# A change to a kernel

A Trainium2 kernel in raw Bass. Each change is traced through the code before it is run; then its result is given, and at the end why.

## The inputs

From the reference program:

~~~python
D_MODEL = 2048
BATCH = 1
SEQ = 512
DEPTH = 1
DEC_BATCH = 8
DEC_SEQ = 8
PAST_LEN = 2048
PAGE_SIZE = 128
HEAD_DIM_A = 64
N_HEADS_A = D_MODEL // 128
N_KV_A = N_HEADS_A // 4
GROUP_A = N_HEADS_A // N_KV_A
WINDOW = 128
ATTN_BLOCK = 128
N_HEADS_R = 8
DK_R = D_MODEL // (4 * N_HEADS_R)
DV_R = 2 * DK_R
RET_CHUNK = 128
PEER_HEADS = 8
N_KEYS = 128
N_EXPERTS = N_KEYS * N_KEYS
PEER_TOPK = 16
D_KEY = 256
D_KEY_HALF = D_KEY // 2
PEER_BLOCK = 128
PLE_DIM = 256
ROPE_THETA = 10000.0
EPS = 1e-6
NEG_INF = -1e30
IN_SIZES = (N_HEADS_A * HEAD_DIM_A, N_KV_A * HEAD_DIM_A, N_KV_A * HEAD_DIM_A,
            N_HEADS_R * DK_R, N_HEADS_R * DK_R, N_HEADS_R * DV_R, N_HEADS_R * DV_R,
            D_MODEL, D_MODEL)
IN_COLS = sum(IN_SIZES)
kernel_name = "hybrid_swa_retention_peer_step"
_drawn_inputs = setup_inputs
def setup_inputs(seed: int = 0) -> dict:
    key = jax.random.key(seed)
    ks = jax.random.split(key, 24)
    f = jnp.float32
    nrm = lambda k, shape, s=1.0: jax.random.normal(k, shape, f) * s
    gain = lambda k, shape: 1.0 + 0.02 * jax.random.normal(k, shape, f)
    return {
        "x_prompt": nrm(ks[0], (BATCH, SEQ, D_MODEL)),
        "x_sample": nrm(ks[1], (DEC_BATCH, DEC_SEQ, D_MODEL)),
        "cache_k_win": nrm(ks[2], (DEPTH, DEC_BATCH, WINDOW, N_KV_A, HEAD_DIM_A)),
        "cache_v_win": nrm(ks[3], (DEPTH, DEC_BATCH, WINDOW, N_KV_A, HEAD_DIM_A)),
        "state_ret": nrm(ks[4], (DEPTH, DEC_BATCH, N_HEADS_R, DK_R, DV_R)),
        "p_prompt": nrm(ks[5], (DEPTH, BATCH, SEQ, PLE_DIM)),
        "p_sample": nrm(ks[6], (DEPTH, DEC_BATCH, DEC_SEQ, PLE_DIM)),
        "ln1": gain(ks[7], (DEPTH, D_MODEL)),
        "w_in": nrm(ks[8], (DEPTH, D_MODEL, IN_COLS), D_MODEL ** -0.5),
        "attn_sinks": nrm(ks[9], (DEPTH, N_HEADS_A), 0.5),
        "ln_ret": gain(ks[10], (DEPTH, N_HEADS_R * DV_R)),
        "w_branch_attn": nrm(ks[11], (DEPTH, N_HEADS_A * HEAD_DIM_A, D_MODEL), (N_HEADS_A * HEAD_DIM_A) ** -0.5),
        "w_branch_ret": nrm(ks[12], (DEPTH, N_HEADS_R * DV_R, D_MODEL), (N_HEADS_R * DV_R) ** -0.5),
        "w_out": nrm(ks[13], (DEPTH, D_MODEL, D_MODEL), D_MODEL ** -0.5),
        "ln2": gain(ks[14], (DEPTH, D_MODEL)),
        "w_peer_query": nrm(ks[15], (DEPTH, D_MODEL, PEER_HEADS * D_KEY), D_MODEL ** -0.5),
        "peer_sub_keys": nrm(ks[16], (DEPTH, 2, N_KEYS, D_KEY_HALF), D_KEY_HALF ** -0.5),
        "peer_u": nrm(ks[17], (DEPTH, N_EXPERTS, D_MODEL), D_MODEL ** -0.5),
        "peer_v": nrm(ks[18], (DEPTH, N_EXPERTS, D_MODEL), PEER_HEADS ** -0.5),
        "ln_ple": gain(ks[19], (DEPTH, D_MODEL)),
        "w_ple_gate": nrm(ks[20], (DEPTH, D_MODEL, D_MODEL), D_MODEL ** -0.5),
        "w_ple_proj": nrm(ks[21], (DEPTH, PLE_DIM, D_MODEL), PLE_DIM ** -0.5),
        "ln_final": gain(ks[22], (D_MODEL,)),
    }
def setup_inputs(seed=0):
    import zlib
    import numpy as np
    out = dict(_drawn_inputs(seed))
    spreads = {}
    factors = {'attn_sinks': 31.979, 'ln_ret': 11.412, 'ln_ple': 200.0, 'ln_final': 22.543, 'ln2': 9.599}
    for name, (base, spread) in spreads.items():
        noise = np.random.default_rng([zlib.crc32(name.encode()), seed]).standard_normal(out[name].shape)
        drawn = base * np.exp(spread * noise) if base else spread * noise
        out[name] = __import__('jax').numpy.asarray(drawn.astype(out[name].dtype))
    for name, factor in factors.items():
        out[name] = (out[name] * factor).astype(out[name].dtype)
    return out
~~~

## The kernel

This version passes the check below. Parts that the changes do not touch are left out, as marked.

~~~python
from contextlib import ExitStack, contextmanager
import numpy as np
import concourse.bass as bass
from concourse import mybir
F32 = mybir.dt.float32
F32R = mybir.dt.float32r
U32 = mybir.dt.uint32
ALU = mybir.AluOpType
ACT = mybir.ActivationFunctionType
AX = mybir.AxisListType
P = 128
D = 2048
KD = D // P
NP_TOK, NB_S, NS_S = 512, 8, 8
T = NP_TOK + NB_S * NS_S
TH = T // 2
# ... lines 17 to 19 left out
HR, DKR, DVR = 8, 64, 128
PH, NK, TOPK = 8, 128, 16
PAST = 2048
EPS = 1e-6
QA, KA, VA, QR, KR, VR = 0, 8, 10, 12, 16, 20
N_FEAT = 28
GR, GA, GB = 0, 8, 24
N_SPILL = 40
B_IN = 0
B_BR = B_IN + (N_FEAT + N_SPILL) * 2
B_O = B_BR + KD * 2
B_Q = B_O + KD * 2
B_U = B_Q + KD * 2
NCHUNK = NK
GRP = 4
NG = NCHUNK // GRP
GT = 48
# ... lines 37 to 43 stand in the diff
N_BLOCKS = B_PG + 36
A_IN, A_BR = 0, N_FEAT
A_O = A_BR + 2 * KD
A_Q = A_O + KD
# ... lines 48 to 52 left out
class Chain:
    def __init__(self, eng, sem):
        self.eng, self.sem, self.n, self.loops = eng, sem, 0, []
    def did(self, ins):
        ins.then_inc(self.sem, 1)
        self.n += 1
    def wait(self, back=0):
        v = self.n - back
        for reg, per in self.loops:
            v = reg * per + v
        self.eng.wait_ge(self.sem, v)
    @contextmanager
    def loop(self, count, per):
        with self.eng.Fori(0, count) as i:
            start = self.n
            self.loops.append((i, per))
            yield i
            self.loops.pop()
            assert self.n - start == per, (self.n - start, per)
        self.n = start + per * count
def at_step(base, loops, scale=1):
    v = base
    for reg, per in loops:
        v = reg * (per * scale) + v
    return v
def halves(ap):
    return ap.rearrange("p (a b) -> p a b", a=2)
def build(nc, d, o):
    ctx = ExitStack()
    with ctx:
        base = (nc.sbuf_base + 63) // 64 * 64
        limit = base + nc.sbuf_bytes_remaining - 64
        def at(name, shape, dt, offset):
# ... lines 86 to 90 left out
        def run(start, *items):
            out = []
            for name, shape, dt in items:
                out.append(at(name, shape, dt, start))
                size = 4
                for s in shape[1:]:
                    size *= s
                start += (size + 31) // 32 * 32
            return out, start
        TB = T * 4
        (raw, whi, wlo), e = run(0, ("w_raw", [P, 2, 8, P], F32), ("w_hi", [P, 2, 8, P], F32R),
                                 ("w_lo", [P, 2, 8, P], F32R))
        (ones, ident, swap, iota, lns, ln_ret, sink_q, nsink_q, sink_r, nsink_r, sub_k, cdec, rms_m, rstd), e = run(
            e, ("ones", [P, P], F32), ("ident", [P, P], F32), ("swap", [P, P], F32), ("iota", [P, P], F32),
            ("lns", [P, 4, KD], F32), ("ln_ret_c", [P, HR], F32), ("sink_q", [P, 8, 2], F32),
            ("nsink_q", [P, 8, 2], F32), ("sink_r", [P, 1], F32), ("nsink_r", [P, 1], F32),
            ("sub_k", [P, 2, NK], F32), ("cdec", [P, 2, 4], F32), ("rms_m", [P, T], F32), ("rstd", [P, T], F32))
        gsp = at("gsp", [P, 2, T], F32, e - 2 * TB)
        rA = e
        rX = rA
        rM = rA + KD * TB
        rH = rA + 38 * TB
        rZ = rH + 32 * TB
# ... lines 114 to 120 stand in the diff
        (pT, att, s_prompt, qx, rot_c, rot_s, qs), _ = run(
            rA + (N_FEAT + 2) * TB, ("pT", [P, 2, 4, P], F32), ("att", [P, 2, 2, P], F32),
            ("s_prompt", [P, 4, P], F32), ("qx", [P, 2, P], F32), ("rot_c", [P, T], F32), ("rot_s", [P, T], F32), ("qs", [P, NB_S, 2, 4 * NS_S], F32))
        (v_tok, k_tok, vr_tok, o_a, o_r), _ = run(
            rH, ("v_tok", [P, TT, 256], F32), ("k_tok", [P, TT, HR, DKR], F32), ("vr_tok", [P, TT, HR, DVR], F32),
            ("o_a", [P, 8, T], F32), ("o_r", [P, HR, T], F32))
        (ck, cv, mask_p, mask_c, mask_n, cross, kdec, mkd, sm, mx, sums, esink, den), _ = run(
            rZ, ("ck", [P, 2, 2, P], F32), ("cv", [P, 2, 256], F32), ("mask_p", [P, 256], F32),
            ("mask_c", [P, P], F32), ("mask_n", [P, NB_S, 64], F32), ("cross", [P, 4, 192], F32),
            ("kdec", [P, HR], F32), ("mkd", [P, HR, NB_S], F32), ("sm", [P, 2, 2, 256], F32),
            ("mx", [P, 2, 4], F32), ("sums", [P, 2, 2], F32), ("esink", [P, 2, 2], F32), ("den", [P, 2, 4], F32))
# ... lines 132 to 138 stand in the diff
        (br_t,), _ = run(rZ, ("br_t", [P, 3, T], F32))
        (qf, work, tv, ti, wv, wi, comb, hot, bv, bi, bab, bf, gij, gmx), _ = run(
            rM, ("qf", [P, 2, T], F32), ("work", [P, TT, NK], F32), ("tv", [P, TT, 16, TOPK], F32),
            ("ti", [P, TT, 16, TOPK], F32), ("wv", [P, TT, TOPK], F32), ("wi", [P, TT, TOPK], U32),
            ("comb", [P, PH, 256], F32), ("hot", [P, P, TOPK], F32), ("bv", [P, TT, PH, TOPK], F32), ("bi", [P, P], U32),
# ... lines 144 to 150 stand in the diff
                                        ("g_in", [P, 2, NGT, 2, GT], F32), ("gl", [P, 2, T], F32))
        (af,), _ = run(rZ, ("af", [P, 2, T], F32))
        (p_hi, p_lo, proj, sg), _ = run(rM, ("p_hi", [P, 2, T], F32R), ("p_lo", [P, 2, T], F32R),
                                        ("proj", [P, KD, T], F32), ("sg", [P, 2, T], F32))
        p_raw = at("p_raw", [P, 2, T], F32, rZ + 4 * TB)
        PS = ctx.enter_context(nc.psum_tensor("PS", [P, 8, 512], F32))
        def ring_a(t):
# ... lines 158 to 166 stand in the diff
            oab m_done sc_mm sc_f ft_x ft_e ft_g tr_g trf_g oh g_mm g_ev gl a_rdy pas asp0 asp1 gl0 gl1""".split()
        S = {n: ctx.enter_context(nc.semaphore("s_" + n)) for n in names}
        s_raw = [S["raw0"], S["raw1"]]
        s_hi, s_lo, s_used, s_free_a, s_free_b = S["hi"], S["lo"], S["used"], S["free_a"], S["free_b"]
        block = ctx.enter_context(nc.Block())
        @block.sync
        def _(sp):
            def loads(b0, b1):
                with sp.Fori(0, (b1 - b0) // 2) as i:
                    for u in range(2):
                        sp.wait_ge(s_lo, i * 2 + (b0 + u - 1))
# ... lines 178 to 182 left out
            for n in range(KD // 2):
                sp.wait_ge(S["h_done"], 3 * KD + 2 * n + 2)
# ... lines 185 to 189 left out
            for u in range(2):
                sp.wait_ge(S[f"spill{u}"], 16 * (N_SPILL // 2))
                sp.wait_ge(S[f"gput{u}"], 16 * (NGT // 2))
                sp.wait_ge(S["s0a" if u == 0 else "s0b"], 64)
                sp.wait_ge(S[f"asp{u}"], 16 * (PRE // 2))
# ... lines 195 to 201 stand in the diff
                pool.dma_start(dst[:], d[name]).then_inc(const, 16)
            pool.dma_start(o["kc"], d["cache_k"][:, NS_S:]).then_inc(out, 16)
            pool.dma_start(o["vc"], d["cache_v"][:, NS_S:]).then_inc(out, 16)
            with pool.Fori(0, N_SPILL // 2) as i:
                for u in range(2):
                    pool.wait_ge(s_free_b, i * 2 + (u + 1))
                    pool.dma_start(d["spill"][i * 2 + u], spill[:, u]).then_inc(S[f"spill{u}"], 16)
            pool.wait_ge(s_used, B_BR)
            for dst, name in ((cos_t, "cos"), (sin_t, "sin"), (mask_p, "mask_p"), (mask_c, "mask_c"),
                              (mask_n, "mask_n"), (cross, "cross"), (kdec, "kdec"), (mkd, "mkd")):
                pool.dma_start(dst[:], d[name]).then_inc(tab, 16)
# ... lines 213 to 215 left out
            pool.wait_ge(S["rope"], 10)
# ... lines 217 to 231 left out
                sem = S["s0a" if t % 2 == 0 else "s0b"]
# ... lines 233 to 236 left out
            for u in range(2):
                pool.wait_ge(S[f"spill{u}"], 16 * (N_SPILL // 2))
            pool.wait_ge(S["gn_dd"], 1)
            for h in range(HR):
                if h >= 2:
                    pool.wait_ge(S["gn_done"], h - 1)
                pool.dma_start(gn_g[:, h % 2], d["spill"][GR + h]).then_inc(S[f"gn{h % 2}"], 16)
            pool.wait_ge(S["oab"], 8)
# ... lines 245 to 248 left out
            with pool.Fori(1, KD // 2) as i:
                for u in range(2):
                    pool.wait_ge(S["m_done"], i * 2 + (u - 1))
                    for r in range(2):
# ... lines 253 to 259 stand in the diff
                                        ).then_inc(s_lo, 1)
            def put(t, loops=()):
                bl, tl = [(r, 4) for r in loops], [(r, 2) for r in loops]
                split(B_U + 2 * t + 2, bl)
                split(B_U + 2 * t + 3, bl)
                pool.wait_ge(s_free_b, at_step(N_SPILL + t + 1, tl))
                pool.dma_start(d["asp"][at_step(t, tl)], gsp[:, t % 2]).then_inc(S[f"asp{t % 2}"], 16)
# ... lines 267 to 304 left out
            pool.wait_ge(s_used, B_PG)
            pool.dma_start(p_raw[:], d["pT"]).then_inc(S["p"], 16)
        @block.scalar
        def _(act):
            def split(b, loops=()):
                act.wait_ge(s_raw[b % 2], at_step(16 * (b // 2 + 1), loops, 8))
                if b >= 2:
                    act.wait_ge(s_used, at_step(b - 1, loops))
                nc.scalar.activation(whi[:, b % 2], raw[:, b % 2], ACT.Copy).then_inc(s_hi, 1)
            def norm(r):
                with act.Fori(0, KD // 2) as i:
# ... lines 316 to 327 stand in the diff
            def spilled(n, t0, func):
                def one(t, loops=()):
                    b = 2 * (N_FEAT + t)
                    split(b + 2, [(r, 4) for r in loops])
                    split(b + 3, [(r, 4) for r in loops])
                    if t >= 2:
                        act.wait_ge(S[f"spill{t % 2}"], at_step(16 * (t // 2), [(r, 1) for r in loops], 16))
                    nc.scalar.activation(halves(spill[:, t % 2]), ring_b(t), func).then_inc(s_free_b, 1)
# ... lines 336 to 379 left out
            def copy_pts(b):
# ... lines 381 to 385 left out
                nc.scalar.activation(pT[:, b % 2, 0], PS[:, 4 + b % 2, 0:P], ACT.Copy).then_inc(S["bs_tc"], 1)
# ... lines 387 to 393 left out
            for n in range(16):
                c, t = n // 4, n % 4
                act.wait_ge(S["rt_o"], n + 1)
                nc.scalar.activation(o_r[:, 2 * t:2 * t + 2, c * P:(c + 1) * P], PS[:, 2:4, 0:P],
                                     ACT.Copy).then_inc(S["ro_c"], 1)
            for t in range(4):
# ... lines 400 to 412 stand in the diff
                    split(b0 + 1, [*loops, (j, 2)])
            weights(B_BR + 2, (B_Q - B_BR) // 2)
            act.wait_ge(s_free_a, A_Q)
            norm(1)
            weights(B_Q + 2, (B_U - B_Q) // 2)
            def gelu_out(t, loops=()):
                if t >= 2:
                    act.wait_ge(S[f"asp{t % 2}"], at_step(16 * (t // 2), loops, 16))
                nc.scalar.activation(halves(gsp[:, t % 2]), ring_b(t), ACT.Gelu).then_inc(s_free_b, 1)
            def plain(t, loops=()):
                bl = [(r, 4) for r in loops]
# ... lines 424 to 437 left out
            def beside(s, loops=()):
                t = PRE_A + s
                bl, ul = [(r, 4) for r in loops], [(r, 24) for r in loops]
# ... lines 441 to 459 left out
            def chunks(b0, t0, loops=()):
                with act.Fori(0, GRP // 2) as j:
                    for u in range(2):
                        bl = [*[(r, 16 * n) for r, n in loops], (j, 4)]
# ... lines 464 to 482 left out
            for n in (KD - 2, KD - 1):
# ... lines 484 to 486 left out
                act.wait_ge(s_used, B_PG + 4 + 2 * n + 2)
                act.wait_ge(S["pas"], n + 1)
                nc.scalar.activation(halves(sg[:, n % 2]), ring_b(n), ACT.Sigmoid).then_inc(s_free_b, 1)
# ... lines 490 to 492 left out
        def _(dve):
            ch = Chain(dve, S["chain"])
            v = nc.vector
            def split(b, loops=()):
                dve.wait_ge(s_hi, at_step(b + 1, loops))
                v.tensor_tensor(wlo[:, b % 2], raw[:, b % 2], whi[:, b % 2].bitcast(F32), ALU.subtract
                                ).then_inc(s_lo, 1)
            def hi_lo(src, hi, lo):
# ... lines 501 to 507 stand in the diff
                ch.wait()
                ch.did(v.tensor_tensor(rms_m[:], rms_m[:], rstd[:], ALU.mult))
                ch.wait()
                ch.did(v.tensor_scalar(rms_m[:], rms_m[:], -0.5, 1.5, ALU.mult, ALU.add))
                ch.wait()
                ch.did(v.tensor_tensor(rstd[:], rstd[:], rms_m[:], ALU.mult))
                ch.wait()
            def norm(r, split_too):
                dve.wait_ge(S["sqm"], KD * (r + 1) + 2)
                v.tensor_scalar(halves(rms_m[:]), PS[:, 4:6, 0:TH], 1.0 / D, EPS, ALU.mult, ALU.add
                                ).then_inc(S["ms"], 1)
# ... lines 519 to 531 stand in the diff
                            v.scalar_tensor_tensor(x[:, i * 2 + u], x[:, i * 2 + u], lns[:, r, bass.ds(i * 2 + u, 1)],
                                                   rstd[:], ALU.mult, ALU.mult).then_inc(S["h_done"], 1)
            def weights(b0, n, loops=()):
                with dve.Fori(0, n) as j:
# ... lines 536 to 544 stand in the diff
                    split(2 * u + 3, [(i, 4)])
                    v.tensor_copy(halves(feat[:, i * 2 + u]), ring_a(u)).then_inc(s_free_a, 1)
            weights(2 * N_FEAT + 2, N_SPILL)
            dve.wait_ge(s_free_a, N_FEAT)
            dve.wait_ge(S["tab"], 16 * 8)
            ROPE = list(range(QA, KA + 2)) + list(range(QR, KR + 4))
            for r, f in enumerate(ROPE):
                s = DKR ** -0.5 if f >= KR else 1.0
                ch.did(v.scalar_tensor_tensor(rot_c[:], feat[:, f], s, cos_t[:], ALU.mult, ALU.mult))
                dve.wait_ge(S["rot"], r + 1)
                v.scalar_tensor_tensor(halves(rot_s[:]), PS[:, 2 * (r % 2):2 * (r % 2) + 2, 0:TH], s,
                                       halves(sin_t[:]), ALU.mult, ALU.mult).then_inc(S["rotf"], 1)
                ch.wait()
                dve.wait_ge(S["rotf"], r + 1)
                v.tensor_tensor(feat[:, f], rot_c[:], rot_s[:], ALU.add).then_inc(S["rope"], 1)
# ... lines 560 to 563 left out
                v.tensor_copy(v_tok[0:n, tt], PS[0:n, 4, 0:256]).then_inc(S["trf_a"], 1)
# ... lines 565 to 570 left out
                    v.tensor_copy(k_tok[0:n, tt], src).then_inc(S["trf_k"], 1)
# ... lines 572 to 649 left out
            for n in range(16):
# ... lines 651 to 662 left out
                else:
# ... lines 664 to 667 left out
                    dst = o_r[:, 2 * t:2 * t + 2, cols]
                    v.tensor_tensor(dst, dst, PS[:, 4:6, 0:P], ALU.add).then_inc(S["rt_of"], 1)
            for t in range(4):
# ... lines 671 to 687 left out
                dst = o_r[:, 2 * t:2 * t + 2, NP_TOK:T]
                v.tensor_tensor(dst, dst, PS[:, 4:6, 0:64], ALU.add).then_inc(S["st_of"], 1)
                dve.wait_ge(S["s0a" if t % 2 == 0 else "s0b"], 16 * (1 + 2 * (t // 2)))
                for q in range(2):
                    dve.wait_ge(S["st_s"], 2 * t + q + 1)
                    st = s0[:, t % 2, 4 * q:4 * q + 4]
                    v.scalar_tensor_tensor(st, st, cdec[:, 1, t:t + 1],
                                           PS[:, 6 + q, :].rearrange("p (b v) -> p b v", b=4),
                                           ALU.mult, ALU.add).then_inc(S["st_sf"], 1)
            dve.wait_ge(S["st_sf"], 8)
            dve.wait_ge(S["st_of"], 4)
            dve.wait_ge(S["rt_of"], 12)
# ... lines 700 to 715 stand in the diff
                ch.did(v.tensor_tensor(gn_d[:, h % 2], gn_d[:, h % 2], gn_g[:, h % 2], ALU.mult))
# ... lines 717 to 724 stand in the diff
                    for r in range(2):
                        b = B_BR + 2 * u + r
                        split(b + 2, [(i, 4)])
                        v.tensor_tensor(halves(br_t[:, r]), ring_a(r), halves(g_ab[:, u, r]), ALU.mult
                                        ).then_inc(s_free_a, 1)
                    dve.wait_ge(s_free_a, i * 4 + (A_BR + 2 * u + 2))
                    ch.did(v.tensor_tensor(br_t[:, 2], br_t[:, 0], br_t[:, 1], ALU.add))
# ... lines 732 to 738 stand in the diff
                    split(B_O + 2 * u + 3, [(i, 4)])
                    xt = halves(x[:, i * 2 + u])
                    v.tensor_tensor(xt, xt, ring_a(u), ALU.add).then_inc(s_free_a, 1)
            dve.wait_ge(s_free_a, A_Q)
            norm(1, True)
            def query(t, loops=()):
                bl = [(r, 4) for r in loops]
                split(B_Q + 2 * t + 2, bl)
                split(B_Q + 2 * t + 3, bl)
                if t or loops:
                    dve.wait_ge(S["sc_mm"], at_step(t, [(r, 2) for r in loops]))
                v.tensor_copy(halves(qf[:, t % 2]), ring_a(t)).then_inc(s_free_a, 1)
            def settled():
                ch.wait()
# ... lines 753 to 785 left out
            for tt in range(TT):
# ... lines 787 to 816 left out
                for s in range(2):
# ... lines 818 to 824 left out
                    ch.wait()
# ... lines 826 to 829 left out
            ch.wait()
            for tt, n in enumerate(ROWS):
                ch.did(v.reciprocal(gmx[0:n, tt], gmx[0:n, tt]))
            ch.wait()
            for tt, n in enumerate(ROWS):
                v.tensor_tensor(gij[0:n, tt, 0].rearrange("p (h k) -> p h k", h=PH), bv[0:n, tt],
                                gmx[0:n, tt].unsqueeze(2).broadcast_to([n, PH, TOPK]), ALU.mult
                                ).then_inc(S["ft_g"], 1)
            for tt, n in enumerate(ROWS):
                dve.wait_ge(S["tr_g"], tt + 1)
# ... lines 840 to 859 stand in the diff
                if c % 2 == 0:
                    dve.wait_ge(S[f"gin{c // 2}"], at_step(16 * (g0 + 1), loops, 16))
                v.tensor_tensor(af[:, c % 2].rearrange("p (a b) -> p a b", a=NGT),
                                gl[:, c % 2].rearrange("p (a b) -> p a b", a=NGT), g_in[:, c // 2, :, c % 2],
                                ALU.mult).then_inc(S["gl"], 1)
                dve.wait_ge(S["gl"], at_step(t + 3, tl))
                hi_lo(af[:, c % 2], a_hi[:, par, c], a_lo[:, par, c]).then_inc(S["a_rdy"], 1)
                dve.wait_ge(S["a_rdy"], at_step(t + 1, tl))
            def from_dram(par, c, g0, loops=()):
                dve.wait_ge(S[f"gl{c % 2}"], at_step(16 * (2 * g0 + c // 2 + 1), loops, 32))
                gated(par, c, g0, loops)
            def chunks(par, b0, g0, loops=()):
                bl, tl = [(r, 16 * n) for r, n in loops], [(r, GRP * n) for r, n in loops]
                for c in range(GRP):
# ... lines 874 to 876 left out
                    dve.wait_ge(s_free_b, at_step(N_SPILL + t + 1, tl))
                    gated(par, c, g0, loops)
            def values_beside(g, loops=()):
                bl, tl = [(r, 8 * n) for r, n in loops], [(r, KD * n) for r, n in loops]
                if g or loops:
                    dve.wait_ge(s_free_a, at_step(A_V + KD * g, tl))
                for j in range(4):
                    for s in range(2):
# ... lines 885 to 893 stand in the diff
                vl = [(r, 8 * n) for r, n in loops]
                dve.wait_ge(s_free_a, at_step(A_V + KD * g0, tl))
                dve.sem_inc(S["passed"], 1)
                with dve.Fori(0, 4) as j:
                    for s in range(2):
# ... lines 899 to 907 stand in the diff
                from_dram(0, c, 0)
            with ch.loop((NPRE - 1) // 2, 2 * GRP) as i:
                for g in range(2):
# ... lines 911 to 917 left out
            dve.wait_ge(s_free_a, A_PG)
            dve.wait_ge(S["p"], 16)
            for k in range(2):
                hi_lo(p_raw[:, k], p_hi[:, k], p_lo[:, k]).then_inc(S["p_done"], 1)
# ... lines 922 to 932 left out
            def ple(t, loops=(), more=True):
                bl, tl = [(r, 4) for r in loops], [(r, 2) for r in loops]
# ... lines 935 to 950 left out
        def _(pe):
            mm = nc.tensor.matmul
            def tile(dst, w, slot_k, xh, xl, ks, first, last, at=0):
                slot, m, kt = slot_k
                wh = whi[:, slot].rearrange("p (m k) c -> p m k c", k=kt)
                wl = wlo[:, slot].rearrange("p (m k) c -> p m k c", k=kt)
                for n, k in enumerate(ks):
                    for r, (w, xx) in enumerate(((wh, xh), (wh, xl), (wl, xh))):
                        for a in range(2):
                            ins = mm(dst[:, a], w[:, m, at + n], xx[:, k, a * TH:(a + 1) * TH],
# ... lines 961 to 969 stand in the diff
                for k in range(KD):
                    pe.wait_ge(S["sq"], KD * r + k + 1)
                    for a in range(2):
                        ins = mm(PS[:, 4 + a, 0:TH], ones[:], sq[:, k % 2, a * TH:(a + 1) * TH],
                                 start=k == 0, stop=k == KD - 1)
                    ins.then_inc(S["sqm"], 1)
# ... lines 976 to 993 stand in the diff
            for r, f in enumerate(ROPE):
                if r >= 2:
                    pe.wait_ge(S["rotf"], r - 1)
# ... lines 997 to 999 left out
                ins.then_inc(S["rot"], 1)
            for tt in range(TT):
                n = ROWS[tt]
                c = slice(tt * P, tt * P + n)
                if tt:
                    pe.wait_ge(S["trf_a"], tt)
                for f in range(2):
                    ins = pe.transpose(PS[0:n, 4, f * P:(f + 1) * P], feat[:, VA + f, c], ident[:])
                ins.then_inc(S["tr_a"], 1)
# ... lines 1009 to 1091 left out
            def b_values(b):
# ... lines 1093 to 1097 left out
                for kv in range(KVA):
                    p, u = kv // 2, kv % 2
                    dst = PS[64 * u:64 * u + 64, 6 + b % 2, 32 * p:32 * p + 32]
# ... lines 1101 to 1145 left out
            for t in range(4):
# ... lines 1147 to 1162 left out
                if t:
                    pe.wait_ge(S["st_sf"], 2 * t)
# ... lines 1165 to 1172 left out
                pe.wait_ge(S["st_at"], t + 1)
                pe.wait_ge(S["ro_c"], 16 + t)
                for u in range(2):
                    ins = mm(PS[:, 2 + u, 0:64], vr_tok[0:64, 4, 2 * t + u], att[0:64, t % 2, u, 0:64],
                             start=True, stop=True)
# ... lines 1178 to 1199 stand in the diff
                    pe.wait_ge(s_free_a, A_BR + 2 * m + r - 1)
                    pe.wait_ge(s_lo, b + 1)
                    tile(ring_a(r), None, (r, 0, 8), xh, xl, range(8), True, True).then_inc(s_used, 1)
            with pe.Fori(2, KD) as m:
                for r, (xh, xl) in enumerate(((oa_hi, oa_lo), (or_hi, or_lo))):
                    pe.wait_ge(s_free_a, m * 2 + (A_BR + r - 1))
# ... lines 1206 to 1217 stand in the diff
                pe.wait_ge(S["sc_f"], at_step(t + 1, l2))
                for tt, n in enumerate(ROWS):
                    ins = mm(PS[0:n, 6 + tt // 4, (tt % 4) * NK:(tt % 4 + 1) * NK], qf[:, t % 2, tt * P:tt * P + n],
# ... lines 1221 to 1248 left out
            pe.sem_inc(S["g_mm"], 2)
            with pe.Fori(0, NGT // 2) as i:
                for c in range(2):
                    t, n = PRE_A + c, 12 * c
                    pe.wait_ge(s_free_b, i * 2 + (N_SPILL + t - 1))
                    for s in range(2):
                        pe.wait_ge(s_lo, i * 4 + (B_U + 2 * t + s + 1))
                        for k in range(8):
                            ins = tile(ring_b(t), None, (s, 0, 8), h_hi, h_lo, [8 * s + k], s + k == 0, s * k == 7,
                                       at=k)
# ... lines 1259 to 1273 left out
            def chunks(b0, g0, loops=()):
                bl, tl = [(r, 16 * n) for r, n in loops], [(r, GRP * n) for r, n in loops]
# ... lines 1276 to 1279 left out
            def values(par, b0, g0, loops=(), per=16):
                bl, tl = [(r, per * n) for r, n in loops], [(r, KD * n) for r, n in loops]
                pe.wait_ge(S["a_rdy"], at_step(GRP * (g0 + 1), [(r, GRP * n) for r, n in loops]))
                pe.sem_inc(S["passed_pe"], 1)
                with pe.Fori(0, 4) as j:
                    for s in range(2):
                        pe.wait_ge(s_lo, at_step(b0 + s + 1, [*bl, (j, 2)]))
                        for m in range(2):
                            pe.wait_ge(s_free_a, at_step(A_V + KD * g0 + 2 * s + m - 1, [*tl, (j, 4)]))
                            tile(ring_a(m), None, (s, m, GRP), a_hi[:, par], a_lo[:, par], range(GRP), True, True
                                 ).then_inc(S["vt"] if m == 0 else s_used, 1)
# ... lines 1291 to 1300 left out
            for q in range(4):
                pe.wait_ge(s_lo, B_PG + q + 1)
                for m in range(4):
                    pe.wait_ge(s_free_a, A_PG + 4 * q + m - 1)
# ... lines 1305 to 1312 stand in the diff
    t = {}
    t["ones"] = np.ones((P, P), f)
    t["ident"] = np.eye(P, dtype=f)
    sw = np.zeros((P, P), f)
# ... lines 1317 to 1322 left out
    t["iota"] = np.tile(np.arange(P, dtype=f), (P, 1))
# ... lines 1324 to 1356 left out
def kernel(**inputs):
# ... lines 1358 to 1380 left out
    arrays = dict(
        w=w, xT=feature_major(g["x_prompt"], g["x_sample"], KD), pT=feature_major(g["p_prompt"], g["p_sample"], 2),
        lns=np.stack([a.reshape(KD, P).T for a in (g["ln1"][0], g["ln2"][0], g["ln_ple"][0], g["ln_final"])], 1),
        ln_ret=g["ln_ret"][0].reshape(HR, P).T,
# ... lines 1385 to 1415 left out
~~~

## The check

Each version is built for the chip and then run in the instruction-level simulator with its race detector on. The run must end, and the outputs must be finite and agree with the reference within bounds. A version can fail by a data race, a semaphore race, a deadlock, NaN or inf, wrong values, a read of memory that it has not written, or a refusal by the build. The simulator fills memory that was never written with NaN and refuses most reads of bytes that still belong to an earlier tile. The race detector takes semaphore waits and drains, with what follows from them, as order. Queue order serves between TensorE's matmuls and transposes, except in the row-tile case below; on another engine it does not order a compute instruction's write after an earlier compute instruction's read, whatever the distance. It also counts as data races, when nothing orders them, two engines on one PSUM bank and 32-partition quadrant, reads included; two matmuls from different row tiles of one tiling mode into one bank and quadrant; and two Pool instructions in which different Q7 cores both read or both write the same 16 partitions, the cores being counted from each operand's start partition. A wait on an engine's compute instruction covers its earlier compute instructions. Most reads of SBUF or PSUM bytes last written under another tensor's name are refused, padding included.

## Change 1, to the kernel above

~~~diff
--- before.py
+++ after.py
@@ -37,7 +37,7 @@
 NGT = T // GT
 NPRE = 8
 PRE = NPRE * GRP
-PRE_A, PRE_B = PRE - NGT - 4, PRE - 4
+PRE_A, PRE_B = PRE - NGT - 6, PRE - 6
 B_V = B_U + PRE * 2
 B_UV = B_V + (NPRE - 1) * 8
 B_PG = B_U + 2 * NCHUNK * 2
@@ -114,7 +114,7 @@
         x = at("x", [P, KD, T], F32, rX)
         h_hi = at("h_hi", [P, KD, T], F32R, rH)
         h_lo = at("h_lo", [P, KD, T], F32R, rH + KD * TB)
-        (sq, hf), _ = run(rZ, ("sq", [P, 2, T], F32), ("hf", [P, 2, T], F32))
+        (sq, hf), _ = run(rZ, ("sq", [P, 2, T], F32), ("hf", [P, 4, T], F32))
         feat = at("feat", [P, N_FEAT, T], F32, rA)
         (cos_t, sin_t, spill), e = run(rA + N_FEAT * TB, ("cos_t", [P, T], F32), ("sin_t", [P, T], F32),
                                        ("spill", [P, 2, T], F32))
@@ -132,7 +132,10 @@
         (s0, intra, intra_s, kb), _ = run(
             rA + VR * TB, ("s0", [P, 2, NB_S, P], F32), ("intra", [P, HR, P], F32),
             ("intra_s", [P, HR, 64], F32), ("kb", [P, 2, NB_S, DKR], F32))
-        (gn_d, gn_sq, gn_g), _ = run(rZ, ("gn_d", [P, 2, T], F32), ("gn_sq", [P, T], F32), ("gn_g", [P, 2, T], F32))
+        (gn_d, gn_sq, gn_g, gn_ms, gn_rs), _ = run(
+            rZ, ("gn_d", [P, 2, T], F32), ("gn_sq", [P, T], F32), ("gn_g", [P, 2, T], F32), ("gn_ms", [P, T], F32),
+            ("gn_rs", [P, T], F32))
+        gn_var, gn_root = (rms_m, gn_ms), (rstd, gn_rs)
         (oa_hi, oa_lo, or_hi, or_lo), e = run(rA, ("oa_hi", [P, 8, T], F32R), ("oa_lo", [P, 8, T], F32R),
                                               ("or_hi", [P, 8, T], F32R), ("or_lo", [P, 8, T], F32R))
         (g_ab,), _ = run(e, ("g_ab", [P, 2, 2, T], F32))
@@ -144,7 +147,7 @@
             ("bab", [P, 2, P], U32), ("bf", [P, 2, P], F32), ("gij", [P, TT, 3, P], F32),
             ("gmx", [P, TT, PH], F32))
         (gij_t, oh_cur, oh_j, oh_i), _ = run(
-            rZ, ("gij_t", [P, T, 3], F32), ("oh_cur", [P, 2, 4, 3], F32), ("oh_j", [P, 2, 4, P], F32),
+            rZ, ("gij_t", [P, T, 3], F32), ("oh_cur", [P, 2, GT, 3], F32), ("oh_j", [P, 2, 4, P], F32),
             ("oh_i", [P, 2, 4, P], F32))
         g_st = at("g_st", [P, 2, NK, GT], F32, rM)
         (a_hi, a_lo, g_in, gl), _ = run(rM, ("a_hi", [P, 2, GRP, T], F32R), ("a_lo", [P, 2, GRP, T], F32R),
@@ -158,9 +161,9 @@
             return PS[:, 2 * (t % 2):2 * (t % 2) + 2, 0:TH]
         def ring_b(t):
             return PS[:, 4 + 2 * (t % 2):6 + 2 * (t % 2), 0:TH]
-        names = """raw0 raw1 hi lo used free_a free_b vt const tab x x2 kv0 kv1 s0a s0b gn0 gn1 gab0 gab1 gin0 gin1
+        names = """raw0 raw1 hi lo used free_a free_b vt const tab x0 x1 x2 x3 x_again kv0 kv1 s0a s0b gn0 gn1 gab0 gab1 gin0 gin1
             p p_done spill0 spill1 gput0 gput1 out win_out kv_out sp_out chain passed passed_pe passed_act
-            sq sqm ms rt h_done rot rotf rope tr_a tr_k tr_v trf_a trf_k trf_v
+            sq sqm ms rt hf hhi h_done rot rotf rope tr_a tr_k tr_v trf_a trf_k trf_v
             as_mm as_m as_e as_p as_t as_tc as_o as_of bs_mm bs_m bs_e bs_p bs_t bs_tc bs_o bs_of
             rt_mm rt_at rt_qx rt_o rt_of rt_s rt_sf ro_c st_mm st_at st_kb st_o st_of st_s st_sf
             gn_mu gn_dd gn_q gn_v gn_vv gn_rt gn_done
@@ -195,7 +198,8 @@
         @block.gpsimd
         def _(pool):
             const, tab, out = S["const"], S["tab"], S["win_out"]
-            pool.dma_start(x[:], d["xT"]).then_inc(S["x"], 16)
+            for q in range(4):
+                pool.dma_start(x[:, 4 * q:4 * q + 4], d["xT"][:, 4 * q:4 * q + 4]).then_inc(S[f"x{q}"], 16)
             for dst, name in ((ones, "ones"), (ident, "ident"), (swap, "swap"), (iota, "iota"), (lns, "lns"),
                               (ln_ret, "ln_ret"), (sink_q, "sink_q"), (sink_r, "sink_r"), (sub_k, "sub_k"),
                               (cdec, "cdec")):
@@ -253,7 +257,7 @@
                         pool.dma_start(g_ab[:, u, r], d["spill"][i * 2 + (u + (GA if r == 0 else GB))]
                                        ).then_inc(S[f"gab{u}"], 16)
             pool.wait_ge(s_used, B_O)
-            pool.dma_start(x[:], d["xT"]).then_inc(S["x2"], 16)
+            pool.dma_start(x[:], d["xT"]).then_inc(S["x_again"], 16)
             def split(b, loops=()):
                 pool.wait_ge(s_hi, at_step(b + 1, loops))
                 nc.gpsimd.tensor_tensor(wlo[:, b % 2], raw[:, b % 2], whi[:, b % 2].bitcast(F32), ALU.subtract
@@ -316,12 +320,23 @@
                     for u in range(2):
                         act.wait_ge(S["sqm"], i * 2 + (KD * r + u + 1))
                         nc.scalar.activation(sq[:, u], x[:, i * 2 + u], ACT.Square).then_inc(S["sq"], 1)
+                roots(r)
+            def roots(r):
                 act.wait_ge(S["ms"], r + 1)
                 nc.scalar.activation(rstd[:], rms_m[:], ACT.Sqrt).then_inc(S["rt"], 1)
+                if r < 3:
+                    with act.Fori(0, KD // 4) as i:
+                        for u in range(4):
+                            act.wait_ge(S["hf"], i * 4 + (KD * r + u + 1))
+                            nc.scalar.activation(h_hi[:, i * 4 + u], hf[:, u], ACT.Copy).then_inc(S["hhi"], 1)
             split(0)
-            act.wait_ge(S["x"], 16)
-            norm(0)
             split(1)
+            for k in range(KD):
+                if k % 4 == 0:
+                    act.wait_ge(S[f"x{k // 4}"], 16)
+                act.wait_ge(S["sqm"], k + 1)
+                nc.scalar.activation(sq[:, k % 2], x[:, k], ACT.Square).then_inc(S["sq"], 1)
+            roots(0)
             with act.Fori(0, N_FEAT) as i:
                 split(2, [(i, 2)])
                 split(3, [(i, 2)])
@@ -400,13 +415,16 @@
                 act.wait_ge(S["st_o"], t + 1)
                 nc.scalar.activation(o_r[:, 2 * t:2 * t + 2, NP_TOK:T], PS[:, 2:4, 0:64],
                                      ACT.Copy).then_inc(S["ro_c"], 1)
-            for h in range(HR):
-                act.wait_ge(S["gn_dd"], h + 1)
+            for h in range(HR + 1):
+                if h < HR:
+                    act.wait_ge(S["gn_dd"], h + 1)
+                    if h >= 1:
+                        act.wait_ge(S["gn_v"], h)
+                    nc.scalar.activation(gn_sq[:], gn_d[:, h % 2], ACT.Square).then_inc(S["gn_q"], 1)
                 if h >= 1:
-                    act.wait_ge(S["gn_v"], h)
-                nc.scalar.activation(gn_sq[:], gn_d[:, h % 2], ACT.Square).then_inc(S["gn_q"], 1)
-                act.wait_ge(S["gn_vv"], h + 1)
-                nc.scalar.activation(rstd[:], rms_m[:], ACT.Sqrt).then_inc(S["gn_rt"], 1)
+                    act.wait_ge(S["gn_vv"], h)
+                    nc.scalar.activation(gn_root[(h - 1) % 2][:], gn_var[(h - 1) % 2][:], ACT.Sqrt
+                                         ).then_inc(S["gn_rt"], 1)
             def weights(b0, n, loops=()):
                 with act.Fori(0, n) as j:
                     split(b0, [*loops, (j, 2)])
@@ -501,7 +519,7 @@
                 ch.did(v.tensor_copy(hi, src))
                 ch.wait()
                 return v.tensor_tensor(lo, src, hi.bitcast(F32), ALU.subtract)
-            def inverse_root():
+            def inverse_root(rstd=rstd, rms_m=rms_m):
                 ch.did(v.reciprocal(rstd[:], rstd[:]))
                 ch.wait()
                 ch.did(v.tensor_tensor(rms_m[:], rms_m[:], rstd[:], ALU.mult))
@@ -519,13 +537,26 @@
                 dve.wait_ge(S["rt"], r + 1)
                 inverse_root()
                 if split_too:
-                    with ch.loop(KD // 2, 4) as i:
-                        for u in range(2):
-                            ch.did(v.scalar_tensor_tensor(hf[:, u], x[:, i * 2 + u], lns[:, r, bass.ds(i * 2 + u, 1)],
-                                                          rstd[:], ALU.mult, ALU.mult))
-                            ch.wait()
-                            hi_lo(hf[:, u], h_hi[:, i * 2 + u], h_lo[:, i * 2 + u]).then_inc(S["h_done"], 1)
-                            dve.wait_ge(S["h_done"], i * 2 + (KD * r + u + 1))
+                    def scaled(k, u):
+                        v.scalar_tensor_tensor(hf[:, u], x[:, k], lns[:, r, bass.ds(k, 1)], rstd[:], ALU.mult, ALU.mult
+                                               ).then_inc(S["hf"], 1)
+                    def low(k, u):
+                        dve.wait_ge(S["hhi"], k + (KD * r + 1))
+                        v.tensor_tensor(h_lo[:, k], hf[:, u], h_hi[:, k].bitcast(F32), ALU.subtract
+                                        ).then_inc(S["h_done"], 1)
+                    scaled(0, 0)
+                    scaled(1, 1)
+                    low(0, 0)
+                    scaled(2, 2)
+                    low(1, 1)
+                    scaled(3, 3)
+                    with dve.Fori(0, KD // 4 - 1) as i:
+                        for u in range(4):
+                            low(i * 4 + (u + 2), (u + 2) % 4)
+                            dve.wait_ge(S["h_done"], i * 4 + (KD * r + u + 1))
+                            scaled(i * 4 + (u + 4), u)
+                    low(KD - 2, 2)
+                    low(KD - 1, 3)
                 else:
                     with dve.Fori(0, KD // 2) as i:
                         for u in range(2):
@@ -536,9 +567,9 @@
                     split(b0, [*loops, (j, 2)])
                     split(b0 + 1, [*loops, (j, 2)])
             split(0)
+            split(1)
             dve.wait_ge(S["const"], 160)
             norm(0, True)
-            split(1)
             with dve.Fori(0, N_FEAT // 2) as i:
                 for u in range(2):
                     split(2 * u + 2, [(i, 4)])
@@ -700,16 +731,27 @@
             dve.wait_ge(S["kv_out"], 32)
             for u in range(2):
                 dve.wait_ge(S["s0a" if u == 0 else "s0b"], 64)
+            def centred(h):
+                dve.wait_ge(S["gn_mu"], h + 1)
+                b = 4 * (h % 2)
+                v.scalar_tensor_tensor(halves(gn_d[:, h % 2]), PS[:, b:b + 2, 0:TH], -1.0 / DVR, halves(o_r[:, h]),
+                                       ALU.mult, ALU.add).then_inc(S["gn_dd"], 1)
+            def variance(h):
+                dve.wait_ge(S["gn_v"], h + 1)
+                b = 4 * (h % 2) + 2
+                v.tensor_scalar(halves(gn_var[h % 2][:]), PS[:, b:b + 2, 0:TH], 1.0 / DVR, EPS, ALU.mult, ALU.add
+                                ).then_inc(S["gn_vv"], 1)
+            centred(0)
+            centred(1)
             for h in range(HR):
-                dve.wait_ge(S["gn_mu"], h + 1)
-                v.scalar_tensor_tensor(halves(gn_d[:, h % 2]), PS[:, 0:2, 0:TH], -1.0 / DVR, halves(o_r[:, h]),
-                                       ALU.mult, ALU.add).then_inc(S["gn_dd"], 1)
-                dve.wait_ge(S["gn_v"], h + 1)
-                v.tensor_scalar(halves(rms_m[:]), PS[:, 2:4, 0:TH], 1.0 / DVR, EPS, ALU.mult, ALU.add
-                                ).then_inc(S["gn_vv"], 1)
+                hi_lo(o_a[:, h], oa_hi[:, h], oa_lo[:, h]).then_inc(S["oab"], 1)
+                if h == 0:
+                    variance(0)
+                if h + 1 < HR:
+                    variance(h + 1)
                 dve.wait_ge(S["gn_rt"], h + 1)
-                inverse_root()
-                ch.did(v.scalar_tensor_tensor(gn_d[:, h % 2], gn_d[:, h % 2], ln_ret[:, h:h + 1], rstd[:],
+                inverse_root(gn_root[h % 2], gn_var[h % 2])
+                ch.did(v.scalar_tensor_tensor(gn_d[:, h % 2], gn_d[:, h % 2], ln_ret[:, h:h + 1], gn_root[h % 2][:],
                                               ALU.mult, ALU.mult))
                 ch.wait()
                 dve.wait_ge(S[f"gn{h % 2}"], 16 * (h // 2 + 1))
@@ -717,8 +759,8 @@
                 ch.wait()
                 hi_lo(gn_d[:, h % 2], or_hi[:, h], or_lo[:, h]).then_inc(S["gn_done"], 1)
                 dve.wait_ge(S["gn_done"], h + 1)
-            for t in range(8):
-                hi_lo(o_a[:, t], oa_hi[:, t], oa_lo[:, t]).then_inc(S["oab"], 1)
+                if h + 2 < HR:
+                    centred(h + 2)
             with ch.loop(KD // 2, 4) as i:
                 for u in range(2):
                     dve.wait_ge(S[f"gab{u}"], i * 32 + 32)
@@ -732,7 +774,7 @@
                     ch.wait()
                     hi_lo(br_t[:, 2], h_hi[:, i * 2 + u], h_lo[:, i * 2 + u]).then_inc(S["m_done"], 1)
                     dve.wait_ge(S["m_done"], i * 2 + (u + 1))
-            dve.wait_ge(S["x2"], 16)
+            dve.wait_ge(S["x_again"], 16)
             with dve.Fori(0, KD // 2) as i:
                 for u in range(2):
                     split(B_O + 2 * u + 2, [(i, 4)])
@@ -840,20 +882,23 @@
                 v.tensor_copy(gij_t[:, tt * P:tt * P + n], PS[:, tt % 4, 0:384].rearrange("p (c t) -> p t c", c=3)[:, 0:n]
                               ).then_inc(S["trf_g"], 1)
             dve.wait_ge(S["trf_g"], TT)
-            with ch.loop(T // 8, 16) as i:
-                for u in range(2):
-                    dve.wait_ge(S["g_mm"], i * 2 + (u + 1))
-                    ch.did(v.tensor_copy(oh_cur[:, u], gij_t[:, bass.ds(i * 8 + 4 * u, 4)]))
+            with ch.loop(NGT // 2, 2 * (1 + 12 * 7)) as i:
+                for u in range(2):
                     ch.wait()
-                    for k in range(4):
-                        ch.did(v.tensor_scalar(oh_j[:, u, k], iota[:], oh_cur[:, u, k, 2:3], None, ALU.is_equal))
-                        last = v.tensor_scalar(oh_i[:, u, k], iota[:], oh_cur[:, u, k, 1:2], oh_cur[:, u, k, 0:1],
-                                               ALU.is_equal, ALU.mult)
-                        if k < 3:
-                            ch.did(last)
-                        else:
-                            last.then_inc(S["oh"], 1)
-                            dve.wait_ge(S["oh"], i * 2 + (u + 1))
+                    ch.did(v.tensor_copy(oh_cur[:, u], gij_t[:, bass.ds(i * (2 * GT) + GT * u, GT)]))
+                    ch.wait()
+                    for n in range(12):
+                        dve.wait_ge(S["g_mm"], i * 24 + (12 * u + n + 1))
+                        for k in range(4):
+                            cur = oh_cur[:, u, 4 * n + k]
+                            ch.did(v.tensor_scalar(oh_j[:, n % 2, k], iota[:], cur[:, 2:3], None, ALU.is_equal))
+                            last = v.tensor_scalar(oh_i[:, n % 2, k], iota[:], cur[:, 1:2], cur[:, 0:1],
+                                                   ALU.is_equal, ALU.mult)
+                            if k < 3:
+                                ch.did(last)
+                            else:
+                                last.then_inc(S["oh"], 1)
+            dve.wait_ge(S["oh"], T // 4)
             def gated(par, c, g0, loops):
                 tl = [(r, GRP * n) for r, n in loops]
                 t = GRP * g0 + c
@@ -885,9 +930,10 @@
                         dve.wait_ge(S["vt"], at_step(8 * g + 2 * j + s + 1, bl))
                         xt = halves(x[:, 4 * j + 2 * s])
                         v.tensor_tensor(xt, xt, ring_a(0), ALU.add).then_inc(s_free_a, 1)
-                        split(B_V + 8 * g + 2 * j + s + 2, bl)
+                        dve.wait_ge(s_used, at_step(B_V + 8 * g + 2 * j + s + 1, bl))
                         xt = halves(x[:, 4 * j + 2 * s + 1])
                         v.tensor_tensor(xt, xt, ring_a(1), ALU.add).then_inc(s_free_a, 1)
+                        split(B_V + 8 * g + 2 * j + s + 2, bl)
                     from_dram((g + 1) % 2, j, g + 1, loops)
             def values(b0, g0, loops=()):
                 bl, tl = [(r, 16 * n) for r, n in loops], [(r, KD * n) for r, n in loops]
@@ -899,9 +945,10 @@
                         dve.wait_ge(S["vt"], at_step(8 * g0 + s + 1, [*vl, (j, 2)]))
                         xt = halves(x[:, j * 4 + 2 * s])
                         v.tensor_tensor(xt, xt, ring_a(0), ALU.add).then_inc(s_free_a, 1)
-                        split(b0 + s + 2, [*bl, (j, 2)])
+                        dve.wait_ge(s_used, at_step(b0 + s + 1, [*bl, (j, 2)]))
                         xt = halves(x[:, j * 4 + (2 * s + 1)])
                         v.tensor_tensor(xt, xt, ring_a(1), ALU.add).then_inc(s_free_a, 1)
+                        split(b0 + s + 2, [*bl, (j, 2)])
             dve.sem_inc(S["gl"], 2)
             dve.wait_ge(s_lo, B_V + 2)
             for c in range(GRP):
@@ -961,9 +1008,16 @@
                                      start=first and n == 0 and r == 0,
                                      stop=last and n == len(ks) - 1 and r == 2)
                 return ins
-            def full_tile(dst, b, xh, xl, loops=()):
+            def full_tile(dst, b, xh, xl, loops=(), h0=None):
                 for s in range(2):
                     pe.wait_ge(s_lo, at_step(b + s + 1, loops))
+                    if h0 is not None:
+                        for k in range(8):
+                            pe.wait_ge(S["h_done"], h0 + 8 * s + k + 1)
+                            ins = tile(dst, None, ((b + s) % 2, 0, 8), xh, xl, [8 * s + k], s + k == 0,
+                                       s * k == 7, at=k)
+                        ins.then_inc(s_used, 1)
+                        continue
                     tile(dst, None, ((b + s) % 2, 0, 8), xh, xl, range(8 * s, 8 * s + 8), s == 0, s == 1
                          ).then_inc(s_used, 1)
             def norm(r):
@@ -976,18 +1030,17 @@
             pe.wait_ge(S["const"], 160)
             pe.sem_inc(S["sqm"], 2)
             norm(0)
-            pe.wait_ge(S["h_done"], KD)
-            def project(ring, s_free, f0, t0, b0, n):
+            def project(ring, s_free, f0, h0, b0, n):
                 for t in range(2):
                     if f0:
                         pe.wait_ge(s_free, f0 + t - 1)
-                    full_tile(ring(t), b0 + 2 * t, h_hi, h_lo)
+                    full_tile(ring(t), b0 + 2 * t, h_hi, h_lo, h0=None if t else h0)
                 with pe.Fori(1, n // 2) as i:
                     for u in range(2):
                         pe.wait_ge(s_free, i * 2 + (f0 + u - 1))
                         full_tile(ring(u), b0 + 2 * u, h_hi, h_lo, [(i, 4)])
             project(ring_a, s_free_a, 0, 0, B_IN, N_FEAT)
-            project(ring_b, s_free_b, 0, 0, B_IN + 2 * N_FEAT, N_SPILL)
+            project(ring_b, s_free_b, 0, None, B_IN + 2 * N_FEAT, N_SPILL)
             ROPE = list(range(QA, KA + 2)) + list(range(QR, KR + 4))
             pe.wait_ge(s_free_a, A_BR)
             pe.wait_ge(s_free_b, N_SPILL)
@@ -1178,22 +1231,26 @@
                 ins.then_inc(S["st_o"], 1)
             pe.wait_ge(S["ro_c"], 20)
             pe.wait_ge(S["st_of"], 4)
-            for h in range(HR):
-                if h:
-                    pe.wait_ge(S["gn_dd"], h)
-                else:
-                    pe.wait_ge(S["st_at"], 4)
-                for a in range(2):
-                    ins = mm(PS[:, a, 0:TH], ones[:], o_r[:, h, a * TH:(a + 1) * TH], start=True, stop=True)
-                ins.then_inc(S["gn_mu"], 1)
-                pe.wait_ge(S["gn_q"], h + 1)
-                if h:
-                    pe.wait_ge(S["gn_vv"], h)
-                for a in range(2):
-                    ins = mm(PS[:, 2 + a, 0:TH], ones[:], gn_sq[:, a * TH:(a + 1) * TH], start=True, stop=True)
-                ins.then_inc(S["gn_v"], 1)
+            pe.wait_ge(S["st_at"], 4)
+            pe.wait_ge(S["st_sf"], 8)
+            for h in range(HR + 1):
+                if h < HR:
+                    if h >= 2:
+                        pe.wait_ge(S["gn_dd"], h - 1)
+                    for a in range(2):
+                        ins = mm(PS[:, 4 * (h % 2) + a, 0:TH], ones[:], o_r[:, h, a * TH:(a + 1) * TH],
+                                 start=True, stop=True)
+                    ins.then_inc(S["gn_mu"], 1)
+                if h >= 1:
+                    pe.wait_ge(S["gn_q"], h)
+                    if h >= 3:
+                        pe.wait_ge(S["gn_vv"], h - 2)
+                    for a in range(2):
+                        ins = mm(PS[:, 4 * ((h - 1) % 2) + 2 + a, 0:TH], ones[:], gn_sq[:, a * TH:(a + 1) * TH],
+                                 start=True, stop=True)
+                    ins.then_inc(S["gn_v"], 1)
             pe.wait_ge(S["oab"], 8)
-            pe.wait_ge(S["gn_vv"], HR)
+            pe.wait_ge(S["gn_done"], HR)
             for m in range(2):
                 for r, (xh, xl) in enumerate(((oa_hi, oa_lo), (or_hi, or_lo))):
                     b = B_BR + 2 * m + r
@@ -1206,12 +1263,12 @@
                     pe.wait_ge(s_lo, m * 2 + (B_BR + r + 1))
                     tile(ring_a(r), None, (r, 0, 8), xh, xl, range(8), True, True).then_inc(s_used, 1)
             pe.wait_ge(S["m_done"], KD)
-            project(ring_a, s_free_a, A_O, 0, B_O, KD)
+            project(ring_a, s_free_a, A_O, None, B_O, KD)
             norm(1)
-            pe.wait_ge(S["h_done"], 2 * KD)
             def query(t, loops=()):
                 pe.wait_ge(s_free_a, at_step(A_Q + t - 1, [(r, 2) for r in loops]))
-                full_tile(ring_a(t), B_Q + 2 * t, h_hi, h_lo, [(r, 4) for r in loops])
+                full_tile(ring_a(t), B_Q + 2 * t, h_hi, h_lo, [(r, 4) for r in loops],
+                          None if t or loops else KD)
             def scores(t, loops=()):
                 l2 = [(r, 2) for r in loops]
                 pe.wait_ge(s_free_a, at_step(A_Q + t + 1, l2))
@@ -1305,8 +1362,7 @@
                     tile(ring_a(m), None, (q % 2, m, 2), p_hi, p_lo, range(2), True, True
                          ).then_inc(S["vt"] if m < 3 else s_used, 1)
             norm(2)
-            pe.wait_ge(S["h_done"], 3 * KD)
-            project(ring_b, s_free_b, N_SPILL + NCHUNK, 0, B_PG + 4, KD)
+            project(ring_b, s_free_b, N_SPILL + NCHUNK, 2 * KD, B_PG + 4, KD)
             norm(3)
 def _tables():
     f = np.float32
~~~

### Trace

**Step 1, the hunks.**
- PRE_A 16→14, PRE_B 28→26, with NGT = 576/48 = 12 and PRE = 32.
- `hf` grows to 4 slots at rZ+2TB..6TB (TB = 2304 bytes).
- `gn_ms` and `gn_rs` are added at rZ+5TB..7TB. `oh_cur` grows to GT rows.
- Semaphores x0..x3, x_again, hf and hhi are new. The x load becomes four DMAs.
- ACT: `split(1)` moves ahead of the norm, the squares follow the x quarters, and `roots` makes `h_hi`. The group-norm loop is skewed by one head.
- DVE: `inverse_root` takes arguments, norm becomes `scaled`/`low`, group norm is pipelined with the `o_a` split inside it, the one-hot loop is nested 6 x 2 x 12, and the value adds wait on `s_used`.
- PE: `full_tile` may wait on h_done per k. Group norm alternates banks 0-3 and 4-7.

**Step 2, space.** The first run is 3 x 8192 = 24576 bytes. The constants add 2048+256+32+64+64+32+32+1024+32+4608 = 8192, so rA = 32768. rZ = 32768 + 70 x 2304 = 194048. The largest tenants of rZ are: attention scratch 15264; group norm 7 x 2304 = 16128; one-hot 6912+1152+4096+4096 = 16256; `sq`+`hf` 13824. The end is base + 210304, against 209312 before. The skill's SBUF page gives about 208 KiB usable, 212992 bytes. Less 64, the slack is 2624 if `remaining` is that figure from base. The exact value is not printed, but 992 more bytes fit the estimate.

**Step 3, x quarters.** ACT waits `x{k//4}` at k = 0, 4, 8, 12. Does DVE read x without a wait? Its norm waits sqm ≥ 18; PE's sums wait sq, and ACT's squares wait all four quarters. Ordered. Squares wait sqm ≥ k+1 with PE's initial 2, so k=2 needs 3, PE's first sum, which frees `sq[0]`. The reload uses x_again on both printed sides.

**Step 4, scaled/low.** DVE issues scaled 0, 1, low 0, scaled 2, low 1, scaled 3. First trip, u=0: low(2) needs hhi ≥ 3, so hf ≥ 3, already issued; h_done ≥ 1, then scaled(4) into slot 0. Low(0) has read slot 0, and it waited for ACT's copy 0. Middle, i=1, u=2: low(8) in slot 0, h_done ≥ 7, scaled(10) in slot 2, last used by 6. Last, i=2, u=3: low(13) in slot 1, h_done ≥ 12, scaled(15) in slot 3; then lows 14 and 15. That is sixteen of each. For r=1 and 2 the counts start at 16 and 32 on every semaphore. Is DVE's own write of hf complete when `low` reads it? hhi(k) waited hf(k+1), so yes.

**Step 5, what hf now covers.** `p_raw` lies at rZ+4TB..6TB, which is hf slots 2 and 3. Could scaled(2) in norm(2) hit `p_raw` early? DVE copies `p_raw` to `p_hi`/`p_lo` first. Norm(2) on DVE waits PE's sums, which follow the PE tiles on `p_hi`. The exact p_done wait on PE is in omitted lines. But DVE's copies of those tiles precede the norm, and `p_raw` is not read after it. At norm(1) the old tenants `gn_g`, `gn_ms` and `br_t` are all behind PE's project and its sums.

**Step 6, h_hi on ACT.** PE's earlier reads of `h_hi` precede the sums ACT waited on. PE reads `h_hi[k]` only after h_done, which follows hhi(k). `feat[0]` overwrites `x[0]`: the first tile has waited h_done 1..16, and each scaled read of x lies behind those.

**Step 7, first tile.** With h0=0 the test is `is not None`, so waits are 1..16. Start is at s+k=0 and stop at s*k=7. Later tiles stand behind these waits. In norm(2), ring_b(0) is banks 4,5, where DVE read the sum; h_done ≥ 33 is later on DVE than that read. Query uses banks 0,1 with 17..32. ACT and DVE wait on no projection tile inside the norm, so no cycle forms.

**Step 8, splits 0 and 1 early.** They need only raw0/raw1 and s_hi. ACT's split(2) waits s_used ≥ 1, after its copies are issued. No wait points backwards.

**Step 9, group norm by hand.** PE h=0: mu0 in banks 0,1. h=1: mu1 in 4,5; gn_q 1; sum0 in 2,3. h=2: gn_dd 1, mu2 in 0,1; gn_q 2; sum1 in 6,7. h=3: gn_dd 2, mu3; gn_q 3 and gn_vv 1; sum2 in 2,3.
DVE runs centred 0 and 1, variance 0 and 1 (gn_v 1, 2), root 0, gn_done 1, centred 2. ACT's square 2 needs gn_dd 3 and gn_v 2, both reachable. Last: centred(7) ends h=5, variance(7) in h=6 needs gn_v 8, from PE h=8 on gn_q 8 and gn_vv 6. ACT h=8 waits gn_vv 8, giving gn_rt 8. No cycle.

**Step 10, its reuse.** Variance(2) writes `rms_m`: sqrt 0 is behind gn_rt 1 and head 0's reads are behind gn_done 1. Root slot 0 is rewritten after gn_vv 3, later still. Square h writes `gn_sq` after gn_v h. Centred(2) writes `gn_d[0]` after square 0, which is behind gn_rt 1. `gn_g` reloads wait gn_done h-1. Entry to banks 4-7 has st_of 4 and st_sf 8; the exit wait gn_done 8 covers DVE's reads of banks 0-3.

**Step 11, o_a split moved up.** `oa_hi`/`oa_lo` cover feat 0..15. Readers on PE and ACT are behind gn_mu 1 (PE waited ro_c 20 and st_of 4). The K/V output DMAs are behind kv_out 32. `s0` starts at rA+20TB, outside. oab now reaches 8 before gn_done 8; the pool's `g_ab` at rA+32TB touches no group-norm tile, and PE waits both.

**Step 12, one-hot.** Chain per trip: 2 x (1+84) = 170. Group m = 24i+12u+n waits g_mm ≥ m+1 with 2 preset, so m=2 needs PE's group 0; 12 is even, so n%2 keeps parity. Last m=143 waits 144. Slices start at 96i+48u, ending at 576. Rewriting `oh_cur[u]`: the uncounted k=3 read of that slot predates the other half's chain waits. `dve.wait_ge(S["oh"], T // 4)` covers the rest before `af`.

**Step 13, value adds.** Removing the split before the add removes an implied wait: s_hi b+3 came after ACT's s_used ≥ b+1. The replacement is s_used ≥ b+1 directly, with loop factors 8n, or 16n and 2 for j. The later split blocks nothing, since PE's next block b+1 is already split.

**Step 14, PRE_A/PRE_B.** Both stay even, so ring and `gsp` parity hold, and 14+12+6 = 32. The loops over them on ACT, PE and the pool are largely left out; nothing printed shows a fixed 4.

**Step 15, weighing.** No printed line yields a fault. The riskiest new accesses are the 4-slot hf over `p_raw` and the two-head group norm, closed by the sqm wait in `norm` and by gn_rt, gn_done and gn_vv. The residue is the unseen PRE loops and the SBUF total. The forecast is a pass.

Verdict before the run: it passes the check (chance of passing: 85 in 100).

### Result

The version passed the check.

## Why change 1 passed

A near version failed with a data race:

~~~text
RaceCondition: Single-core race (core 0)
READ(or_hi_112) without proper synchronization with prior op WRITE(or_hi_112) which is DVE instruction #797, but this READ is only synchronized with DVE instructions through #789.
Prior Instruction I-3603 : DVE TensorCopy wait:S[s_chain]>=312 out=[dt.float32r@or_hi_112_set+4032:[[4608, 128], [1, 576]]] in=[dt.float32@gn_d_105_set+576:[[1152, 128], [1, 576]]]  update:S[s_chain]++1
[cut]
~~~

From that version to this one:

~~~diff
--- before.py
+++ after.py
@@ -1251,5 +1251,5 @@
                     ins.then_inc(S["gn_v"], 1)
             pe.wait_ge(S["oab"], 8)
-            pe.wait_ge(S["gn_vv"], HR)
+            pe.wait_ge(S["gn_done"], HR)
             for m in range(2):
                 for r, (xh, xl) in enumerate(((oa_hi, oa_lo), (or_hi, or_lo))):
~~~

The change splits `o_a` inside the head loop, so `hi_lo(o_a[:, h], ...)` for head 7 raises `oab` to 8 before DVE starts the rest of head 7. In the kernel before the change that split came after the whole head loop, and `pe.wait_ge(S["oab"], 8)` therefore also covered every write of `or_hi` and `or_lo`. Now `variance(7)` is issued in trip 6, so neither `gn_vv` at 8 nor `oab` at 8 covers head 7's closing `hi_lo(gn_d[:, h % 2], or_hi[:, h], or_lo[:, h])`. `pe.wait_ge(S["gn_done"], HR)` does: head 7's last subtraction raises `gn_done` to 8.

The near version waited `pe.wait_ge(S["gn_vv"], HR)` there. Its message names the write at `or_hi_112_set+4032`, which is 7 x 576, head 7, by DVE #797, while the read is ordered only through #789. The reader is not printed; likely it is a PE matmul of the branch product, and #789 likely the last increment of `oab`.

The rule comes from the check: a wait on an engine's compute instruction covers that one and its earlier compute instructions, never later ones. The Trainium skill's architecture page says the same engines run in parallel and meet only through semaphores. A near version's run on a chip is not run.

The trace in hindsight. The forecast was right. Step 11 decided it: "oab now reaches 8 before gn_done 8" and "PE waits both". Neither step 10 nor step 11 names `or_hi` or `or_lo` as what the wait protects; step 10 credits `gn_done` 8 only with "DVE's reads of banks 0-3", which `gn_vv` at 8 also covered. Step 2 leaned on an unprinted byte budget, step 5 on a left-out `p_done` wait and step 14 on left-out loops; the pass settles these doubts for the build and the simulator.

To carry over. When work that raises a semaphore is moved ahead of other writes on the same engine, list each consumer that relied on that semaphore for those other writes, and check that it now waits on a compute instruction's increment at or after the last of them, or is ordered behind them by another wait or drain.
